# Issue order of short matmul runs on the tensor engine: chained priorities, and explicit waits before attention scores

A Trainium2 kernel in Tile, reviewed for correctness before it was run.

## The reference

~~~python
import jax, jax.numpy as jnp
from jax import lax
import numpy as np
D_MODEL = 1024
BATCH = 1
SEQ = 128
DEPTH = 1
DEC_BATCH = 1
DEC_SEQ = 512
PAST_LEN = 256
GRID_W = 64
WIN_H = 8
WIN_W = 16
HEAD_DIM = 64
A_HEADS = 8
A_WIDTH = A_HEADS * HEAD_DIM
R_HEADS = 4
R_KEY_DIM = 64
R_VAL_DIM = 64
R_WIDTH = R_HEADS * R_KEY_DIM
F_GROUPS = 4
F_GROUP_DIM = 64
F_WIDTH = F_GROUPS * F_GROUP_DIM
MIX_WIDTH = A_WIDTH + R_WIDTH + F_WIDTH
IN_COLS = 4 * A_WIDTH + 5 * R_WIDTH + 2 * F_WIDTH
CHUNK = 64
Q_BLOCK = 128
EPS = 1e-6
kernel_name = "hybrid_natten_hgrn2_fnet_diffusion_step"
def _rmsnorm(x, g):
    x32 = x.astype(jnp.float32)
    y = x32 * lax.rsqrt(jnp.mean(x32 * x32, axis=-1, keepdims=True) + EPS)
    return (y * g.astype(jnp.float32)).astype(x.dtype)
def _split_columns(p):
    sizes = [A_WIDTH] * 4 + [R_WIDTH] * 5 + [F_WIDTH] * 2
    out, start = [], 0
    for s in sizes:
        out.append(p[..., start:start + s])
        start += s
    return out
def _heads(t, n):
    return t.reshape(t.shape[:-1] + (n, t.shape[-1] // n))
def _context_attention(q, k, v):
    B, S, H, dh = q.shape
    nb = S // Q_BLOCK
    qb = q.reshape(B, nb, Q_BLOCK, H, dh).transpose(1, 0, 2, 3, 4)
    scale = dh ** -0.5
    def blk(qi):
        s = jnp.einsum('bqhd,bkhd->bhqk', qi, k).astype(jnp.float32) * scale
        p = jax.nn.softmax(s, axis=-1).astype(v.dtype)
        return jnp.einsum('bhqk,bkhd->bqhd', p, v)
    o = lax.map(blk, qb)
    return o.transpose(1, 0, 2, 3, 4).reshape(B, S, H, dh)
def _neighbourhood_attention(q, k, v, k_ctx, v_ctx, rpb):
    B, N, H, dh = q.shape
    rows = N // GRID_W
    kh = min(WIN_H, rows)
    qg = q.reshape(B, rows, GRID_W, H, dh)
    kg = k.reshape(B, rows, GRID_W, H, dh)
    vg = v.reshape(B, rows, GRID_W, H, dh)
    cols = jnp.arange(GRID_W)
    c0 = jnp.clip(cols - WIN_W // 2, 0, GRID_W - WIN_W)
    col_in = (cols[None, :] >= c0[:, None]) & (cols[None, :] < c0[:, None] + WIN_W)
    col_idx = jnp.clip(cols[None, :] - cols[:, None] + WIN_W - 1, 0, 2 * WIN_W - 2)
    scale = dh ** -0.5
    def one_row(r):
        r0 = jnp.clip(r - kh // 2, 0, rows - kh)
        q_r = lax.dynamic_index_in_dim(qg, r, axis=1, keepdims=False)
        k_r = lax.dynamic_slice_in_dim(kg, r0, kh, axis=1)
        v_r = lax.dynamic_slice_in_dim(vg, r0, kh, axis=1)
        row_idx = r0 + jnp.arange(kh) - r + WIN_H - 1
        bias = rpb[:, row_idx[:, None, None], col_idx[None]]
        s_lat = jnp.einsum('bqhd,bjkhd->bhqjk', q_r, k_r).astype(jnp.float32) * scale
        s_lat = s_lat + bias.transpose(0, 2, 1, 3)[None].astype(jnp.float32)
        s_lat = jnp.where(col_in[:, None, :], s_lat, -jnp.inf)
        s_ctx = jnp.einsum('bqhd,bphd->bhqp', q_r, k_ctx).astype(jnp.float32) * scale
        s = jnp.concatenate([s_lat.reshape(B, H, GRID_W, kh * GRID_W), s_ctx], axis=-1)
        p = jax.nn.softmax(s, axis=-1).astype(v.dtype)
        v_all = jnp.concatenate([v_r.reshape(B, kh * GRID_W, H, dh), v_ctx], axis=1)
        return jnp.einsum('bhqk,bkhd->bqhd', p, v_all)
    o = lax.map(one_row, jnp.arange(rows))
    return o.transpose(1, 0, 2, 3, 4).reshape(B, N, H, dh)
def _hgrn_gates(z, lb):
    log_f = jnp.logaddexp(jnp.log(lb), jnp.log1p(-lb) + jax.nn.log_sigmoid(z))
    k = (1.0 - lb) * jax.nn.sigmoid(-z)
    return log_f, k
def _hgrn_scan(q, k, v, log_f, s0):
    B, N, H, _ = q.shape
    nc = N // CHUNK
    def to_chunks(t):
        return t.reshape(B, nc, CHUNK, H, t.shape[-1]).transpose(1, 0, 3, 2, 4)
    causal = jnp.tril(jnp.ones((CHUNK, CHUNK), dtype=bool))
    def step(s, inp):
        qc, kc, vc, gc = inp
        G = jnp.cumsum(gc, axis=2)
        diff = G[:, :, :, None, :] - G[:, :, None, :, :]
        decay = jnp.exp(jnp.where(causal[:, :, None], diff, -jnp.inf))
        attn = jnp.einsum('bhtd,bhsd,bhtsd->bhts', qc, kc, decay)
        o = jnp.einsum('bhtd,bhde->bhte', qc * jnp.exp(G), s) + jnp.einsum('bhts,bhse->bhte', attn, vc)
        G_last = G[:, :, -1:, :]
        s_new = jnp.exp(G_last[:, :, 0, :])[..., None] * s + jnp.einsum(
            'bhsd,bhse->bhde', kc * jnp.exp(G_last - G), vc)
        return s_new, o
    s_fin, o = lax.scan(step, s0, (to_chunks(q), to_chunks(k), to_chunks(v), to_chunks(log_f)))
    o = o.transpose(1, 0, 3, 2, 4).reshape(B, N, H, v.shape[-1])
    return o, s_fin
def _hgrn_bidir(qr, zf, zb, ir, lb_f, lb_b, s0):
    f32 = jnp.float32
    q = jax.nn.silu(_heads(qr.astype(f32), R_HEADS))
    v = _heads(ir.astype(f32), R_HEADS)
    s0 = s0.astype(f32)
    lf_f, k_f = _hgrn_gates(_heads(zf.astype(f32), R_HEADS), lb_f.reshape(R_HEADS, R_KEY_DIM))
    lf_b, k_b = _hgrn_gates(_heads(zb.astype(f32), R_HEADS), lb_b.reshape(R_HEADS, R_KEY_DIM))
    flip = lambda t: t[:, ::-1]
    o_f, s_f = _hgrn_scan(q, k_f, v, lf_f, s0[:, 0])
    o_b, s_b = _hgrn_scan(flip(q), flip(k_b), flip(v), flip(lf_b), s0[:, 1])
    return o_f + flip(o_b), jnp.stack([s_f, s_b], axis=1)
def _fourier(u, w_f):
    B, N, _ = u.shape
    ug = u.astype(jnp.float32).reshape(B, N, F_GROUPS, F_GROUP_DIM)
    y = jnp.fft.fftn(ug, axes=(1, 3), norm='ortho').real.reshape(B, N, F_WIDTH).astype(u.dtype)
    return y @ w_f
def _trunk_layer(x, mod, g_pre, w_in, rpb, lb_f, lb_b, g_hgrn, w_fnet, w_out, g_post,
                 ctx_kv=None, ctx_state=None):
    shift, scale, gate = jnp.split(mod, 3, axis=-1)
    h = _rmsnorm(x, g_pre) * (1 + scale) + shift
    proj = h @ w_in
    qa, ka, va, ga, qr, zf, zb, ir, gr, uf, gf = _split_columns(proj)
    qa, ka, va = _heads(qa, A_HEADS), _heads(ka, A_HEADS), _heads(va, A_HEADS)
    B, N, _ = x.shape
    if ctx_kv is None:
        oa = _context_attention(qa, ka, va)
        s0 = jnp.zeros((B, 2, R_HEADS, R_KEY_DIM, R_VAL_DIM), jnp.float32)
    else:
        oa = _neighbourhood_attention(qa, ka, va, ctx_kv[0], ctx_kv[1], rpb)
        s0 = ctx_state
    o_r, s_fin = _hgrn_bidir(qr, zf, zb, ir, lb_f, lb_b, s0)
    o_r = _rmsnorm(o_r, g_hgrn.reshape(R_HEADS, R_VAL_DIM)).reshape(B, N, R_WIDTH).astype(x.dtype)
    o_f = _fourier(uf, w_fnet)
    mixed = jnp.concatenate([
        oa.reshape(B, N, A_WIDTH) * jax.nn.silu(ga),
        o_r * jax.nn.silu(gr),
        o_f * jax.nn.silu(gf)], axis=-1)
    out = mixed @ w_out
    x = x + gate * _rmsnorm(out, g_post)
    return x, ka, va, s_fin
def setup_inputs(seed: int = 0) -> dict:
    key = jax.random.key(seed)
    ks = jax.random.split(key, 17)
    nrm = jax.random.normal
    f32 = jnp.float32
    return {
        'x_prompt': nrm(ks[0], (BATCH, SEQ, D_MODEL), f32),
        'x_sample': nrm(ks[1], (DEC_BATCH, DEC_SEQ, D_MODEL), f32),
        'cache_attn_k': nrm(ks[2], (DEC_BATCH, DEPTH, PAST_LEN, A_HEADS, HEAD_DIM), f32),
        'cache_attn_v': nrm(ks[3], (DEC_BATCH, DEPTH, PAST_LEN, A_HEADS, HEAD_DIM), f32),
        'state_hgrn': 0.5 * nrm(ks[4], (DEC_BATCH, DEPTH, 2, R_HEADS, R_KEY_DIM, R_VAL_DIM), f32),
        'c': nrm(ks[5], (DEC_BATCH, D_MODEL), f32),
        'c_ctx': nrm(ks[6], (D_MODEL,), f32),
        'w_ada': 0.5 * D_MODEL ** -0.5 * nrm(ks[7], (DEPTH, D_MODEL, 3 * D_MODEL), f32),
        'b_ada': 0.02 * nrm(ks[8], (DEPTH, 3 * D_MODEL), f32),
        'g_pre': 1.0 + 0.02 * nrm(ks[9], (DEPTH, D_MODEL), f32),
        'w_in': D_MODEL ** -0.5 * nrm(ks[10], (DEPTH, D_MODEL, IN_COLS), f32),
        'rpb': 0.1 * nrm(ks[11], (DEPTH, A_HEADS, 2 * WIN_H - 1, 2 * WIN_W - 1), f32),
        'lb_logits': nrm(ks[12], (2, DEPTH, R_WIDTH), f32),
        'g_hgrn': 1.0 + 0.02 * nrm(ks[13], (DEPTH, R_WIDTH), f32),
        'w_fnet': F_WIDTH ** -0.5 * nrm(ks[14], (DEPTH, F_WIDTH, F_WIDTH), f32),
        'w_out': MIX_WIDTH ** -0.5 * nrm(ks[15], (DEPTH, MIX_WIDTH, D_MODEL), f32),
        'g_post': 1.0 + 0.02 * nrm(ks[16], (DEPTH, D_MODEL), f32),
    }
def reference(x_prompt, x_sample, cache_attn_k, cache_attn_v, state_hgrn, c, c_ctx,
              w_ada, b_ada, g_pre, w_in, rpb, lb_logits, g_hgrn, w_fnet, w_out, g_post):
    lb = jnp.cumsum(jax.nn.softmax(lb_logits.astype(jnp.float32), axis=1), axis=1)
    lb = jnp.maximum(lb - lb[:, :1], 0.0)
    yp, ys = x_prompt, x_sample
    new_k, new_v, new_s = [], [], []
    for l in range(DEPTH):
        params = (g_pre[l], w_in[l], rpb[l], lb[0, l], lb[1, l], g_hgrn[l], w_fnet[l], w_out[l], g_post[l])
        mod_ctx = jax.nn.silu(c_ctx) @ w_ada[l] + b_ada[l]
        yp, k_l, v_l, s_l = _trunk_layer(yp, mod_ctx, *params)
        new_k.append(k_l)
        new_v.append(v_l)
        new_s.append(s_l.astype(x_prompt.dtype))
        mod_lat = (jax.nn.silu(c) @ w_ada[l] + b_ada[l])[:, None, :]
        ys, _, _, _ = _trunk_layer(ys, mod_lat, *params,
                                   ctx_kv=(cache_attn_k[:, l], cache_attn_v[:, l]),
                                   ctx_state=state_hgrn[:, l])
    new_cache_k = jnp.stack(new_k, axis=1)
    new_cache_v = jnp.stack(new_v, axis=1)
    new_state_hgrn = jnp.stack(new_s, axis=1)
    return (yp, ys, new_cache_k, new_cache_v, new_state_hgrn)
_drawn_inputs = setup_inputs
def setup_inputs(seed=0):
    import zlib
    import numpy as np
    out = dict(_drawn_inputs(seed))
    spreads = {}
    factors = {'state_hgrn': 27.651,
     'g_pre': 2.856,
     'rpb': 8.0,
     'g_hgrn': 26.296,
     'g_post': 23.794,
     'cache_attn_k': 8.0,
     'cache_attn_v': 8.0}
    for name, (base, spread) in spreads.items():
        noise = np.random.default_rng([zlib.crc32(name.encode()), seed]).standard_normal(out[name].shape)
        drawn = base * np.exp(spread * noise) if base else spread * noise
        out[name] = __import__('jax').numpy.asarray(drawn.astype(out[name].dtype))
    for name, factor in factors.items():
        out[name] = (out[name] * factor).astype(out[name].dtype)
    return out
~~~

## The kernel before

This version passed the check below.

Parts that the change does not touch are left out, as marked.

~~~python
import numpy as np
from contextlib import ExitStack
import concourse.bass as bass
import concourse.tile as tile
from concourse import mybir
from concourse.masks import make_identity
from concourse._compat import with_exitstack
F32 = mybir.dt.float32
F32R = mybir.dt.float32r
U32 = mybir.dt.uint32
ACT = mybir.ActivationFunctionType
ALU = mybir.AluOpType
AX = mybir.AxisListType
PSUM = bass.MemoryType.PSUM
P = 128
D = 1024
KT = 8
NT = 640
EPS = 1e-6
LEVELS = [1, 2, 4, 8, 16, 32, 64]
BLOCKS = ["zf0", "zf1", "zb0", "qr0", "zb1", "qr1", "ir0", "ir1", "gr0", "gr1", "va0", "qa0", "ka0", "ga0", "gf0", "va1",
          "qa1", "ka1", "ga1", "gf1", "va2", "qa2", "ka2", "ga2", "ga3", "va3", "qa3", "ka3", "uf0", "uf1"]
TOKENS = ("ir",)
WB = {"raw": 2, "hi": 3, "lo": 3, "t": 18, "pe": 2, "o": 4, "cf": 3, "pb": 5, "pf": 3, "s": 8, "m": 4, "row": 2, "tbl": 1, "pT": 8, "vs": 2, "kc": 4}
RAW = ["vs", "pT", "pT", "pT"] * 4
EARLY = 3
FILL = "zb0 qr0 zb1 qr1 ir0 P0 P1 ga0 P2 gr0 gr1 ga1 P3 gf0 gf1 uf0 F0 ga2 ga3"
WG = 18
AHEAD = 2
LAT = {"row": 0.5, "h": 4.5, "lvl": 3.6, "z": 3.0, "pd": 4.5, "evac": 1.2, "kt": 1.2, "st": 3.0, "norm": 3.5,
       "prep": 5.0, "sm": 4.0, "pT": 1.6, "mx": 2.0}
IN_ORDER = False
TCKW = {"schedule_with_timeline_sim": True}
class Order:
    def __init__(self):
        self.now, self.streams, self.events = 0.0, [], {}
    def add(self, gen):
        self.streams.append([gen, self.now])
    def set(self, name, lat):
        self.events[name] = self.now + lat
    def until(self, t):
        return max(0.0, t - self.now)
    def run(self):
        while self.streams:
# ... lines 45 to 52 left out
            except StopIteration:
                self.streams.remove(s)
                continue
            s[1] = y if isinstance(y, str) else self.now + (y or 0.0)
@with_exitstack
def mixer_kernel(ctx: ExitStack, tc: tile.TileContext, A, O):
    nc = tc.nc
    sc, ve, gp, te, sy = nc.scalar, nc.vector, nc.gpsimd, nc.tensor, nc.sync
    cp = ctx.enter_context(tc.tile_pool(name="cp", bufs=1))
    big = ctx.enter_context(tc.tile_pool(name="big", bufs=1))
    wp = ctx.enter_context(tc.tile_pool(name="wp", bufs=1))
    tp = ctx.enter_context(tc.tile_pool(name="tp", bufs=WB["t"]))
    sp = ctx.enter_context(tc.tile_pool(name="sp", bufs=WB["s"]))
    ps = ctx.enter_context(tc.tile_pool(name="ps", bufs=8, space=PSUM))
    od = Order()
    NE, QE, KE, CE = ve, ve, ve, ve
# ... lines 69 to 72 left out
    def T(cols=NT, dt=F32, tag=""):
        return tp.tile([P, NT], dt, tag="t", name=nm("t" + tag))[:, :cols]
    def PE_():
        return tp.tile([P, 512], F32, tag="pe", name=nm("pe"), bufs=WB["pe"])
    def S(cols):
        if cols <= 16:
            return sp.tile([P, 16], F32, tag="s", name=nm("s"))[:, :cols]
        return sp.tile([P, 320], F32, tag="m", name=nm("m"), bufs=WB["m"])[:, :cols]
    def C():
        return sp.tile([P, 256], F32, tag="cf", name=nm("cf"), bufs=WB["cf"])
    def PB(tag="b"):
        return ps.tile([P, 512], F32, tag=tag, name=nm("pb"), bufs=WB["p" + tag])
    last_tr = [None]
    def mm(out, lhsT, rhs, start=True, stop=True):
        n, m = rhs.free_size(), lhsT.free_size()
        od.now += 1e-3 * (n * 0.4167 * 4 if rhs.dtype == F32 else max(n * 0.4167, m * 0.83)) + 2e-3
        return te.matmul(out, lhsT, rhs, start=start, stop=stop).ins
    def follow(chain, ins):
        if chain:
            tc.add_manual_dep(ins, chain[-1].name, mybir.DependencyInfo(mybir.DependencyClass.NoSync,
                                                                        mybir.DependencyReason.DATA), reason="turns")
        chain.append(ins)
    def tr(out, src):
        od.now += 0.107
        last_tr[0] = te.transpose(out, src, ident).ins
    def split(src, hi, lo, hi_eng=None, lo_eng=None):
        (sc.copy if hi_eng is None else hi_eng.tensor_copy)(hi, src)
        (ve if lo_eng is None else lo_eng).tensor_sub(lo, src, hi.bitcast(F32))
    ident = cp.tile([P, P], F32, tag="ident", name="ident")
    make_identity(nc, ident)
    def const(name, shape, dt=F32, dma=gp.dma_start):
        t = cp.tile([P, *shape], dt, tag=name, name=name)
        if name in A:
            dma(t, A[name])
        return t
    cc = const("cc", [KT, 2], dma=sy.dma_start)
    lbl = const("lbl", [2, 2], dma=sy.dma_start)
    bss = const("bss", [KT, 2])
    gpre = const("gpre", [KT])
    sel = const("sel", [2, P])
    RS = [slice(0, 64), slice(64, 128)]
    eps = cp.tile([P, 1], F32, tag="eps", name="eps")
    ve.memset(eps, EPS)
    lb, lb1 = const("lb", [2, 2]), const("lb1", [2, 2])
    ve.tensor_sub(lb, lbl, lbl)
    sc.activation(lb, lb, ACT.Exp)
    ve.reciprocal(lb1, lb)
    ve.tensor_mul(lb, lb, lb1)
    ve.tensor_sub(lb, lb, lb)
    ve.tensor_scalar_max(lb, lb, 0.0)
    ve.tensor_scalar(lb1, lb, -1.0, 1.0, op0=ALU.mult, op1=ALU.add)
    def rsqrt_mean(ss, n):
        sc.activation(ss, ss, ACT.Sqrt, bias=eps, scale=1.0 / n)
        ve.reciprocal(ss, ss)
    csil = const("csil", [KT, 32])
    gp.memset(csil, 0.0)
    sc.activation(csil[:, :, 0:2], cc, ACT.Silu)
    wdma, nb = [], [1]
    def load_raw(src, tag, shape=(KT, P)):
        t = (tp if tag == "vs" else wp).tile([P, *shape], F32, tag=tag, name=nm(tag), bufs=WB[tag])
        with tc.issue_after(wdma[-1]) if wdma else ExitStack():
            wdma.append(sy.dma_start(t, src).ins)
        return t
    def split_w(raw, lo_eng=None, shape=(KT, P), tags=("hi", "lo")):
        hi, lo = [wp.tile([P, *shape], F32R, tag=t, name=nm(t), bufs=WB[t]) for t in tags]
        split(raw, hi, lo, lo_eng=lo_eng)
        return hi, lo
    def load_w(src, lo_eng=None, shape=(KT, P), tags=("raw", "hi", "lo")):
        return split_w(load_raw(src, tags[0], shape), lo_eng, shape, tags[1:])
    def load(t, src):
        with tc.issue_after(wdma[-1]) if wdma else ExitStack():
            sy.dma_start(t, src)
    def mod_cols(out, w):
        t = od.now
        for k in range(KT):
            o = out[32 * (k % 4):32 * (k % 4) + 32, :]
            mm(o, csil[:, k, :], w[:, k, :], start=(k < 4), stop=(k >= 4))
        od.now = t + 0.45
    shift, G, rstd = const("shift", [KT, 2]), const("G", [KT, 2]), const("rstd", [5])
    hT = [big.tile([P, KT, NT], F32R, tag=f"hT{j}", name=f"hT{j}") for j in range(2)]
    xa, xb = [T(tag="xa") for _ in range(5)], [T(384, tag="xb") for _ in range(5)]
    def xcols(i, k):
        return (xa[i] if k < 5 else xb[i])[:, k % 5 * P:k % 5 * P + P]
    zf_w, zf_acc = [], [[PB("f"), PB("f")], [PB("f"), PB()]]
    def mm3(out, w, k, u, first, last):
        for a, (ww, hh) in enumerate(((w[0], 0), (w[0], 1), (w[1], 0))):
            mm(out, ww[:, k, :], hT[hh][:, k, 320 * u:320 * u + 320], start=(first and a == 0), stop=(last and a == 2))
    HF = (slice(0, 320), slice(320, 640))
    def load_x():
# ... lines 162 to 164 left out
    def scale_x():
        for i in range(5):
            ss2 = S(2)
            sc.activation(T(), xa[i], ACT.Square, accum_out=ss2[:, 0:1])
            ve.tensor_tensor_reduce(PE_()[:, 0:384], xb[i], xb[i], 1.0, 0.0, op0=ALU.mult, op1=ALU.add,
                                    accum_out=ss2[:, 1:2])
            ve.tensor_add(rstd[:, i:i + 1], ss2[:, 0:1], ss2[:, 1:2])
            rsqrt_mean(rstd[:, i:i + 1], D)
            ve.tensor_scalar(xa[i], xa[i], rstd[:, i:i + 1], 0.0, op0=ALU.mult, op1=ALU.add)
            ve.tensor_scalar(xb[i], xb[i], rstd[:, i:i + 1], 0.0, op0=ALU.mult, op1=ALU.add)
    def modulated(k, pm):
        h, px = T(), PB()
        for i in range(1, 5):
            tr(px[:, (i - 1) * P:i * P], xcols(i, k))
        sc.activation(h[:, P:NT], px, ACT.Identity, bias=shift[:, k, 1:2], scale=G[:, k, 1:2])
        tr(pm[:, 384:512], xcols(0, k))
        sc.activation(h[:, 0:P], pm[:, 384:512], ACT.Identity, bias=shift[:, k, 0:1], scale=G[:, k, 0:1])
        ve.tensor_copy(hT[0][:, k, :], h)
        ve.tensor_sub(hT[1][:, k, :], h, hT[0][:, k, :].bitcast(F32))
        od.set(f"h{k}", LAT["h"])
    def start_stream():
        load_x()
        raws, zraw = [], []
        def loads(k):
            for u in range(2):
                raws.append(load_raw(A["wss"][2 * k + u], RAW[2 * k + u]))
            if k < 2:
                zraw.append(load_raw(A["win"][k], "raw"))
        for k in range(EARLY):
            loads(k)
        scale_x()
        od.now = 11.0
        for k in range(KT):
            if k + EARLY < KT:
                loads(k + EARLY)
            row = sp.tile([P, 256], F32, tag="AC", name=nm("row"), bufs=2)
            pm = PB()
            for u in range(2):
                mod_cols(pm[:, u * P:(u + 1) * P], raws[2 * k + u])
            yield 0
            ve.tensor_copy(row, pm[:, 0:256])
            yield LAT["row"]
            for u in range(2):
                tr(pm[:, u * P:(u + 1) * P], row[:, u * P:(u + 1) * P])
            pt = S(4)
            ve.reduce_sum(pt, pm[:, 0:256].rearrange("p (u g r) -> p u r g", u=2, r=32)[:, :, 0:2, :], axis=AX.X)
            ve.tensor_scalar(G[:, k, :], pt[:, 0:2], bss[:, k, 0:1], 1.0, op0=ALU.add, op1=ALU.add)
            ve.tensor_scalar_mul(G[:, k, :], G[:, k, :], gpre[:, k:k + 1])
            ve.tensor_scalar_add(shift[:, k, :], pt[:, 2:4], bss[:, k, 1:2])
            modulated(k, pm)
            if k < 2:
                zf_w.append(split_w(zraw[k]))
            if k == 1:
                od.set("zw", 0.0)
# ... lines 219 to 232 left out
    od.add(zf_stream())
    def block(name, use, lo_eng=ve):
        w = load_w(A["win"][BLOCKS.index(name)], lo_eng)
        for u in range(2):
            acc = PB("bf"[u] if name == "zb0" else "f")[:, 0:320]
            for k in range(KT):
                if name == "zb0" and u == 0 and f"h{k}" not in od.events:
# ... lines 240 to 263 left out
    def query(p, z, u):
# ... lines 265 to 267 left out
        if u == 1:
            od.set(f"z{p}", LAT["z"])
    def by_token(src):
        pt = PB(), PB("f")
        for i in range(5):
            tr(pt[i // 4][:, i % 4 * P:i % 4 * P + P], src[:, i * P:(i + 1) * P])
        return [(slice(4 * j, 4 + j), pt[j][:, 0:(4, 1)[j] * P].rearrange("p (i e) -> p i e", e=P)) for j in range(2)]
    def token_blocks(name, use, tokens, lo_eng=ve):
        w = [load_w(A["win"][BLOCKS.index(name) + j], lo_eng) for j in range(2)]
        w = [[t.rearrange("p a b -> p (a b)").rearrange("p (k e) -> p k e", e=256) for t in ww] for ww in w]
        for i0, n in ((0, 2), (2, 2), (4, 1)):
            acc = PB("f")[:, 0:256 * n].rearrange("p (i e) -> p i e", e=256)
            for i in range(n):
                for k in range(KT):
                    for a, (hh, part) in enumerate(((0, 0), (1, 0), (0, 1))):
                        mm(acc[:, i, :], tokens(hT[hh][:, k, :], i0 + i), w[k // 4][part][:, k % 4, :],
                           start=(k == 0 and a == 0), stop=(k == KT - 1 and a == 2))
                    if k % 2 and k < KT - 1:
                        yield 0
            use(acc, i0, n)
            yield 0
        for _ in range(2):
            od.set(f"block{nb[0]}", 0.0)
            nb[0] += 1
    def value_blocks():
        for p in range(2):
            vr[p] = T().rearrange("p (i e) -> p i e", e=P)
        def use(z, i0, n):
            for p in range(2):
                sc.copy(vr[p][:, i0:i0 + n, :], z[:, :, p * P:(p + 1) * P])
        yield from token_blocks("ir0", use, lambda t, i: t[:, i * P:(i + 1) * P], ve)
        od.set("v", 1.0)
    mx, branch = [None] * 8, [None] * 8
    def mixed(j, gate=None, result=None):
        if gate is not None:
            mx[j] = gate
        if result is not None:
            branch[j] = result
        if mx[j] is not None and branch[j] is not None:
            branch[j](mx[j])
            od.set(f"m{j}", LAT["mx"])
    late = {}
    def late_consts():
        yield "zf"
        late["masks"] = sp.tile([P, 8, P], U32, tag="masks", name="masks", bufs=1)
# ... lines 313 to 324 left out
    def recurrence(p):
# ... lines 326 to 333 left out
        ve.tensor_mul(qk, qk, q)
        AL = wp.tile([P, 2, 4, P], F32, tag="pT", name=nm("AL"), bufs=WB["pT"])
        AC = sp.tile([P, 2, P], F32, tag="AC", name=nm("AC"), bufs=2)
        def unit(i, hh):
            return AC[:, hh, :] if i == 4 else AL[:, hh, i, :]
        def level(KB, QB, li):
            mk = late["masks"][:, li, :].unsqueeze(1)
            for i0, i1 in ((0, 4), (4, 5)):
                pa = [PB(), PB()]
                t, chain = od.now, []
                for i in range(i0, i1):
                    for hh in (1, 0):
                        ins = mm(pa[hh][:, (i - i0) * P:(i - i0 + 1) * P], KB[RS[hh], i * P:(i + 1) * P],
                                 QB[RS[hh], i * P:(i + 1) * P])
                        follow(chain, ins)
                od.now = 0.5 * (t + od.now)
                for hh in range(2):
                    out = AL[:, hh] if i0 == 0 else AC[:, hh:hh + 1, :]
                    src = pa[hh][:, :(i1 - i0) * P].rearrange("p (a t) -> p a t", t=P)
                    if li == 0:
                        sc.copy(out, src)
                    else:
                        ve.copy_predicated(out, mk.to_broadcast([P, i1 - i0, P]), src)
        for li, h in enumerate(LEVELS):
            QB, KB = T(), T()
            QB1, QB2 = halves(QB, h)
            KB1, KB2 = halves(KB, h)
            qf1, qf2 = halves(qf, h)
            qb1, qb2 = halves(qb, h)
# ... lines 363 to 374 left out
            if li == 0:
                Tf, Tb = S(320), S(320)
            else:
                Tf, Tb = f1, b1
            ve.tensor_mul(Tf, f1, f2)
            ve.tensor_mul(Tb, b1, b2)
            yield (LAT["lvl"] if li else 2.5)
            level(KB, QB, li)
        pd = PB()
        for i in range(5):
            mm(pd[:, 2 * i:2 * i + 2], qk[:, i * P:(i + 1) * P], late["bones"])
        dg = S(10)
        ve.tensor_scalar_mul(dg, pd[:, 0:10], 0.5)
# ... lines 388 to 404 left out
        for d in range(2):
            Td = (Tf, Tb)[d]
            pst = PB()
            for a, i in enumerate([0] + order[d][:3]):
                mm(pst[:, a * P:(a + 1) * P], kt[d][:, a * P:(a + 1) * P], vr[p][:, i, :])
            fin = sp.tile([P, 64], F32, tag="fin", name=nm("fin"), bufs=2)
            for hh in range(2):
                ve.tensor_copy(fin[RS[hh], :], pst[RS[hh], 64 * hh:64 * hh + 64])
            sy.dma_start(O["o_st"][d, p], fin)
            sall = T(512)
            gp.memset(sall, 0.0)
            for a, i in enumerate(order[d]):
                for hh in range(2):
                    r = RS[hh]
                    cdst = slice(a * P + 64 * hh, a * P + 64 * hh + 64)
                    if a == 0:
                        gp.tensor_copy(sall[r, cdst], late["st"][r, p, d, :])
                    else:
                        ip = order[d][a - 1]
                        cs = slice((a - 1) * P + 64 * hh, (a - 1) * P + 64 * hh + 64)
# ... lines 425 to 429 left out
        for i in range(5):
            o = po[i // 4][:, i % 4 * P:i % 4 * P + P]
            if i > 0:
                mm(o, qf[:, i * P:(i + 1) * P], Sst[0][i], start=True, stop=False)
                mm(o, qb[:, i * P:(i + 1) * P], Sst[1][i], start=False, stop=False)
            for hh in range(2):
                mm(o[:, 64 * hh:64 * hh + 64], unit(i, hh), vr[p][:, i, 64 * hh:64 * hh + 64], start=(i == 0), stop=(i == 0 or hh == 1))
        os_, sq, ss = T(), T(), S(10)
        sc.copy(os_[:, 0:512], po[0])
        sc.copy(os_[:, 512:NT], po[1][:, 0:P])
        sc.activation(sq, os_, ACT.Square)
        ve.reduce_sum(ss, sq.rearrange("p (a e) -> p a e", e=64), axis=AX.X)
        rsqrt_mean(ss, 64)
        ve.tensor_mul(os_.rearrange("p (a e) -> p a e", e=64), os_.rearrange("p (a e) -> p a e", e=64), bc(ss, 64))
        yield LAT["norm"]
        def result(g):
            gv = g.rearrange("p (i e) -> p i e", e=P)
            for sl, src in by_token(os_):
                ve.tensor_mul(gv[:, sl, :], src, gv[:, sl, :])
        mixed(4 + p, result=result)
        yield 0
    GATE = {"gr": 4, "ga": 0, "gf": 6}
    def gate_block(name):
        j = GATE[name[:2]] + int(name[2])
        g = T(tag="g")
        def use(z, u):
            twice_silu(g[:, HF[u]], z)
            if u == 0:
                return
            if j in (4, 5):
                ve.tensor_scalar(g, g, late["ghg"][:, j - 4:j - 3], 0.5, op0=ALU.mult, op1=ALU.mult)
            mixed(j, gate=g)
        yield from block(name, use)
    att = [None] * 4
    def attention_blocks(p):
        tbl = sp.tile([P, 2, 2, 256], F32, tag="tbl", name=nm("tbl"), bufs=WB["tbl"])
        kf, kcf = T(tag="k"), C()
        vcf = C().rearrange("p (j e) -> p j e", e=P)
        load(kcf, A["kc"][p])
        load(vcf, A["vc"][:, :, p * P:(p + 1) * P])
        load(tbl, A["tbl"][p])
        vT, q = T(), T(tag="q")
        qs = [T(tag="qs", dt=F32R) for _ in range(2)]
        ks = [T(tag="ks", dt=F32R) for _ in range(2)]
        kcs = [sp.tile([P, 256], F32R, tag="kc", name=nm("kc"), bufs=WB["kc"]) for _ in range(2)]
        vs = tp.tile([P, 2, 7, P], F32R, tag="vs", name=nm("vs"), bufs=WB["vs"])
        att[p] = (tbl, qs, ks, kcs, vs)
        RW = slice(0, 3), slice(3, 8)
        def latent(z, u):
# ... lines 479 to 485 left out
        def use_q(z, u):
# ... lines 487 to 493 left out
            if u == 0:
                return
            split(q, *qs, ve, QE)
        def use_k(z, u):
            if u == 0:
# ... lines 499 to 502 left out
            if u == 0:
                return
            split(kf, *ks, ve, KE)
            od.set(f"a{p}", LAT["prep"])
        yield from block(f"va{p}", use_v)
        q_gen = block(f"qa{p}", use_q)
        yield next(q_gen)
        yield next(q_gen)
        vp = by_token(vT)
        for hh in range(2):
            for sl, src in vp + [(slice(5, 7), vcf)]:
                split(src[:, :, RS[hh]], vs[:, hh, sl, RS[hh]], vs[:, hh, sl, RS[1 - hh]])
        split(kcf, *kcs, ve, CE)
        yield 0
        yield from q_gen
        yield from block(f"ka{p}", use_k)
    def attention(p):
        yield f"a{p}"
        tbl, qs, ks, kcs, vs = att[p]
        def scores(outs, qt, keys, chain):
            cols, t = slice(qt * P, (qt + 1) * P), od.now
            for n, (a, b) in enumerate(((0, 0), (0, 1), (1, 0))):
                for hh in (1, 0):
                    follow(chain, mm(outs[hh], qs[a][RS[hh], cols], keys(b)[RS[hh]], start=(n == 0), stop=(n == 2)))
            od.now = 0.5 * (t + od.now)
        os_ = tp.tile([P, NT], F32, tag="o", name=nm("o"), bufs=WB["o"])
        def softmax_context():
            pss, pes = [PB(), PB()], []
            scores([t[:, 0:P] for t in pss], 0, lambda b: ks[b][:, 0:P], [])
            for hh in range(2):
                m, pe = S(4), PE_()
                ve.reduce_max(m[:, 0:1], pss[hh][:, 0:P], axis=AX.X)
                ve.tensor_scalar_mul(m[:, 1:2], m[:, 0:1], -1.0)
                sc.activation(pe[:, 0:P], pss[hh][:, 0:P], ACT.Exp, bias=m[:, 1:2], accum_out=m[:, 2:3])
                ve.reciprocal(m[:, 2:3], m[:, 2:3])
                NE.tensor_scalar(pe[:, :P], pe[:, :P], m[:, 2:3], 0.5, op0=ALU.mult, op1=ALU.mult)
                pes.append(pe)
            return pes
        def latent_keys(b, qt):
            if qt < 3:
                return ks[b][:, P + qt * P:P + qt * P + 256]
            return ks[b][:, P:NT].rearrange("p (j t) -> p j t", t=P)[:, 0:4:3, :]
        def softmax_latent(qt):
            pss, pes, chain = [PB(), PB()], [], []
            scores([t[:, 256:512] for t in pss], 1 + qt, lambda b: kcs[b], chain)
            scores([t[:, 0:256] for t in pss], 1 + qt, lambda b: latent_keys(b, qt), chain)
            for hh in range(2):
                m, pe, sb, ss = S(4), PE_(), S(256), pss[hh]
                ve.reduce_max(m[:, 0:1], ss[:, 256:512], axis=AX.X)
                ve.tensor_tensor_reduce(sb, ss[:, 0:256], tbl[:, int(qt == 3), hh, :], 1.0, m[:, 0:1],
                                        op0=ALU.add, op1=ALU.max, accum_out=m[:, 1:2])
                ve.tensor_scalar_mul(m[:, 1:2], m[:, 1:2], -1.0)
                sc.activation(pe[:, 256:512], ss[:, 256:512], ACT.Exp, bias=m[:, 1:2], accum_out=m[:, 3:4])
                sc.activation(pe[:, 0:256], sb, ACT.Exp, bias=m[:, 1:2], accum_out=m[:, 2:3])
                ve.tensor_add(m[:, 2:3], m[:, 2:3], m[:, 3:4])
                ve.reciprocal(m[:, 2:3], m[:, 2:3])
                NE.tensor_scalar(pe, pe, m[:, 2:3], 0.5, op0=ALU.mult, op1=ALU.mult)
                pes.append(pe)
            return pes
        def evac(out, src, r, o):
            sc.copy(out, src[o, :])
            ve.tensor_add(out, src[r, :], out)
        def context_rest(hh, pe):
            r, o = RS[hh], RS[1 - hh]
            ptr = PB()
            tr(ptr[:, 0:P], pe[:, 0:P])
            pc = [sp.tile([P, P], F32R, tag="pc", name=nm("pc"), bufs=2) for _ in range(2)]
            split(ptr[:, 0:P], pc[0], pc[1])
            tr_c = last_tr[0]
            yield LAT["pT"]
            last_tr[0] = tr_c
            for a in range(2):
                mm(ptr[:, P:2 * P], vs[:, hh, 0, :], pc[a], start=(a == 0), stop=(a == 1))
            evac(os_[r, 0:P], ptr[:, P:2 * P], r, o)
        def transposes(qt, pe, pT):
            ptr = PB()
            for g in range(4):
                gd = 1 - g if (qt == 1 and g < 2) else g
                tr(ptr[:, gd * P:(gd + 1) * P], pe[:, g * P:(g + 1) * P])
            for b in range(2):
                split(ptr[:, b * 256:b * 256 + 256].rearrange("p (g t) -> p g t", t=P),
                      pT[b][0][:, :, qt, :], pT[b][1][:, :, qt, :])
        def weighted(hh, pT):
            r, o = RS[hh], RS[1 - hh]
            po = PB()
            n = 0
            for kt_ in (5, 6, 1, 2, 3, 4):
                for a in range(2):
                    if kt_ >= 5:
                        out, mv = po, pT[1][a][:, kt_ - 5, :, :].rearrange("p q t -> p (q t)")
                    elif kt_ == 1:
                        out, mv = po.rearrange("p (q t) -> p q t", t=P)[:, 0:4:3, :], pT[0][a][:, 0, 0:4:3, :]
                    else:
                        j = kt_ - 2
                        out = po[:, j * P:(j + 2) * P]
                        mv = pT[0][a][:, (1, 0, 1)[j], j:j + 2, :].rearrange("p q t -> p (q t)")
                    mm(out, vs[:, hh, kt_, :], mv, start=(n == 0), stop=(n == 11))
                    n += 1
            evac(os_[r, P:NT], po, r, o)
        pTs = [None, None]
        pend, done = [], []
        def finish_unit(u):
            qt, pes, t = u
            if od.until(t) > 0:
                yield od.until(t)
            for hh in range(2):
                if qt == 4:
                    yield from context_rest(hh, pes[hh])
                else:
                    if qt == 0:
                        pTs[hh] = [[wp.tile([P, 2, 4, P], F32R, tag="pT", name=nm("pT"), bufs=WB["pT"])
                                    for _ in range(2)] for _ in range(2)]
                    transposes(qt, pes[hh], pTs[hh])
                    yield 0
            done.append(last_tr[0])
        for n, qt in enumerate((0, 1, 2, 3, 4)):
            with tc.issue_after(done[n - AHEAD]) if n >= AHEAD else ExitStack():
                pes = softmax_context() if qt == 4 else softmax_latent(qt)
            pend.append((qt, pes, od.now + LAT["sm"]))
            yield 0
            if len(pend) == AHEAD:
                yield from finish_unit(pend.pop(0))
                yield 0
        yield LAT["pT"]
        for hh in range(2):
            weighted(hh, pTs[hh])
# ... lines 629 to 643 left out
    def fourier_blocks():
        cs64 = sp.tile([P, 2, P], F32, tag="cs", name=nm("cs"), bufs=1)
# ... lines 646 to 648 left out
        for u in range(2):
            uT[u] = [T(dt=F32R) for _ in range(2)]
            yield from block(f"uf{u}", lambda z, h, u=u: split(z, *[t[:, HF[h]] for t in uT[u]]))
        for g in range(2):
            WCS[g] = [T(512, dt=F32R) for _ in range(2)]
            pw = PB("f")
            for a in range(2):
                mm(pw[:, a * 256:(a + 1) * 256], cs64[:, a, :], wfi[:, g * 256:(g + 1) * 256])
            sc.mul(WCS[g][0], pw, 0.5)
            ve.scalar_tensor_tensor(WCS[g][1], pw, 0.5, WCS[g][0].bitcast(F32), op0=ALU.mult, op1=ALU.subtract)
        yield LAT["evac"]
    def fourier():
        Z = [None] * 5
        for i in range(5):
            pz = PB("f")
            for g in range(2):
                for a, (au, aw) in enumerate(((0, 0), (0, 1), (1, 0))):
                    mm(pz, uT[g][au][:, i * P:(i + 1) * P], WCS[g][aw], start=(g == 0 and a == 0), stop=(g == 1 and a == 2))
            Z[i] = T(512)
            sc.copy(Z[i], pz)
# ... lines 669 to 677 left out
        H = [None] * 4
# ... lines 679 to 687 left out
        for u in range(2):
            pf = PB("f"), PB("f")
            for j in (4, 1, 3, 2, 0):
                src = Z[0] if j == 4 else H[j]
                for a in range(2):
                    mm(pf[j // 4][:, j % 4 * P:j % 4 * P + P], src[:, a * 256 + u * P:a * 256 + (u + 1) * P], dft[a][:, j * P:(j + 1) * P],
                       start=(a == 0), stop=(a == 1))
            def result(t, pf=pf):
# ... lines 696 to 701 left out
    def gate_vectors():
        selr = cp.tile([P, 2, P], F32R, tag="selr", name="selr")
        gp.tensor_copy(selr, sel)
        for q in range(8):
# ... lines 706 to 708 left out
            if q % 4 == 0:
                gbias = T(512), T(512)
                for t, name in zip(gbias, ("bgate", "gpost")):
                    load(t, A[name][hf * 512:hf * 512 + 512].partition_broadcast(P))
                if True:
                    if q == 0:
                        gc = sp.tile([P, 2, 512], F32, tag="masks", name="gc", bufs=1)
                    gg[0][hf], gg[1][hf] = gc[:, hf, :], T(512)
                else:
                    gg[0][hf], gg[1][hf] = T(512), T(512)
            if q % 2 == 0:
                rows = [sp.tile([P, 256], F32R, tag="AC", name=nm("row"), bufs=2) for _ in range(2)]
            pm, es = PB("f"), slice(q % 2 * P, q % 2 * P + P)
            mod_cols(pm[:, 0:P], w)
            split(pm[:, 0:P], *[t[:, es] for t in rows])
            if q % 2 == 0:
                continue
            yield 1.0
            pg, cs = PB("f"), slice(q % 4 * P - P, q % 4 * P + P)
            for d in range(2):
                for a in range(2):
                    mm(pg[:, d * 256:d * 256 + 256], selr[:, d, :], rows[a], start=(a == 0), stop=(a == 1))
            for d in range(2):
                g = gg[d][hf][:, cs]
                ve.tensor_add(g, pg[:, d * 256:d * 256 + 256], gbias[0][:, cs])
                ve.tensor_mul(g, g, gbias[1][:, cs])
    mh = [None] * KT
    kord = (4, 5, 0, 1, 6, 7, 2, 3)
    def out_mm(po, w, i, k, first, last):
        for a, (pw, hh) in enumerate(((0, 0), (0, 1), (1, 0))):
            mm(po, mh[k][hh][:, i * P:(i + 1) * P], w[pw], start=(first and a == 0), stop=(last and a == 2))
    def out_units(hf, late):
        units = {}
        for kk in (2, 0, 1, 3):
            w = load_w(A["wout"][hf, kk], shape=(2, 512), tags=("raw", "pT", "pT") if kk in late else ("raw", "hi", "lo"))
            for j in range(2):
                units[2 * kk + j] = (w[0][:, j, :], w[1][:, j, :])
        return units
    pos = [[None, None] for _ in range(5)]
    def out_first():
        for k in kord[:2]:
            t = tp.tile([P, 2, NT], F32R, tag="vs", name=nm("mh"), bufs=WB["vs"])
            mh[k] = [t[:, j, :] for j in range(2)]
        mh[kord[2]] = [tp.tile([P, NT], F32R, tag="o", name=nm("mh"), bufs=WB["o"]) for _ in range(2)]
        rest = [big.tile([P, KT, NT], F32R, tag=f"hT{j}", name=f"mh{j}") for j in range(2)]
        for k in kord[3:]:
            mh[k] = [t[:, k, :] for t in rest]
        units = out_units(0, (3,))
        banks = [PB() for _ in range(4)]
        for n, k in enumerate(kord):
            yield f"m{k}"
            split(mx[k], *mh[k])
            yield 1.8
            for i in range(4):
                out_mm(banks[i], units[k], i, k, n == 0, n == KT - 1)
                yield 0
        banks.append(PB("b" if WB["pb"] > 4 else "f"))
        for n, k in enumerate(kord):
            out_mm(banks[4], units[k], 4, k, n == 0, n == KT - 1)
        for i in range(5):
            pos[i][0] = banks[i]
        yield 0
    def out_second():
# ... lines 772 to 776 left out
        for i in range(5):
            w = 512 if i < 4 else 256
            ssb, r = S(4), S(1)
            pieces = [(pos[i][0], 0, slice(0, 512))]
            y = [T(512), T(512)]
            def piece(j):
                po, u, cs = pieces[j]
                sc.activation(T(512)[:, cs], po[:, 0:cs.stop - cs.start], ACT.Square, accum_out=ssb[:, j:j + 1])
                if cs.stop == 512 and u == 1:
                    sc.activation(r, ssb[:, j:j + 1], ACT.Sqrt, bias=r, scale=1.0 / D)
                else:
                    ve.tensor_scalar(r, ssb[:, j:j + 1], 1.0 / D, r if j else EPS, op0=ALU.mult, op1=ALU.add)
                ve.tensor_mul(y[u][:, cs], po[:, 0:cs.stop - cs.start], gg[int(i > 0)][u][:, cs])
            piece(0)
            for c in range(0, 512, w):
                po, cs = PB("f"), slice(c, c + w)
                pieces.append((po, 1, cs))
                for n, k in enumerate(kord):
                    out_mm(po[:, 0:w], [t[:, cs] for t in units[k]], i, k, n == 0, n == KT - 1)
# ... lines 796 to 802 left out
    def fill():
        yield "h4"
        for step in FILL.split():
            if step == "|":
                yield 0
                continue
            n, p = step[:2], int(step[-1])
            if n == "zb":
                yield from block(step, lambda z, u: gate(p, 1, z, u), ve)
            elif n == "qr":
                yield from block(step, lambda z, u: query(p, z, u), ve)
            elif n == "ir":
                yield from value_blocks()
# ... lines 816 to 821 left out
            elif n == "F0":
                od.streams.insert(0, [fourier(), od.now])
            else:
                yield from gate_block(step)
        yield from out_first()
# ... lines 827 to 839 left out
def pe_in_order(tc):
    prev = None
    for ins in tc.nc.cur_bb.bb.instructions:
        if ins.engine == mybir.EngineType.PE:
            if prev is not None:
                tc.add_manual_dep(ins, prev.name, mybir.DependencyInfo(mybir.DependencyClass.NoSync,
                                                                       mybir.DependencyReason.DATA), reason="order")
            prev = ins
def _consts():
    f = np.float32
# ... lines 850 to 874 left out
def _bias_index():
# ... lines 876 to 878 left out
    for t in range(2):
        if t == 0:
            qc = 8 + np.arange(16)
            kcol = np.stack([np.arange(16), 16 + np.arange(16)])
        else:
            qc = np.concatenate([56 + np.arange(8), np.arange(8)])
            kcol = np.stack([np.arange(16), 48 + np.arange(16)])
        qr_ = np.repeat(np.arange(8), 16)
        qc_ = np.tile(qc, 8)
        kr_ = np.tile(np.repeat(np.arange(8), 16), 2)
        kc_ = np.concatenate([np.tile(kcol[0], 8), np.tile(kcol[1], 8)])
# ... lines 890 to 893 left out
    return ri, ci, ok
def _blocks(w, cols):
    return w[:, cols].reshape(KT, P, len(cols)).transpose(1, 0, 2)
def prepare(inp):
# ... lines 898 to 931 left out
_OUTS = {"o_y": (NT, D), "o_k": (4, P, P), "o_v": (4, P, P), "o_st": (2, 2, P, 64)}
# ... lines 933 to 938 left out
def kernel(**inputs):
# ... lines 940 to 943 left out
    A = {k: nc.dram_tensor(k, v.shape, mybir.dt.from_np(v.dtype), kind="ExternalInput").ap() for k, v in arrays.items()}
    O = {k: nc.dram_tensor(k, s, F32, kind="ExternalOutput").ap() for k, s in _OUTS.items()}
# ... lines 946 to 950 left out
~~~

## The change

The change keeps each short run of matmuls together on the tensor engine: the modulation columns, the recurrence levels and the attention scores. The first matmul of a run competes at normal priority, and every later one is issued at high priority behind its predecessor. Before a unit's score run starts, its first matmul waits for the exponentials of the unit two back and for the latest split of transposed probabilities. The PSUM banks the run needs should then be free, so the run should not stall in the middle.

~~~diff
--- before.py
+++ after.py
@@ -86,9 +86,14 @@
     def mm(out, lhsT, rhs, start=True, stop=True):
         n, m = rhs.free_size(), lhsT.free_size()
         od.now += 1e-3 * (n * 0.4167 * 4 if rhs.dtype == F32 else max(n * 0.4167, m * 0.83)) + 2e-3
         return te.matmul(out, lhsT, rhs, start=start, stop=stop).ins
-    def follow(chain, ins):
+    def run_mm(chain, *args, after=(), **kw):
+        with tc.high_priority() if chain else ExitStack():
+            ins = mm(*args, **kw)
+        for a in () if chain else after:
+            tc.add_manual_dep(ins, a.name, mybir.DependencyInfo(mybir.DependencyClass.Sync, mybir.DependencyReason.DATA),
+                              reason="banks")
         if chain:
             tc.add_manual_dep(ins, chain[-1].name, mybir.DependencyInfo(mybir.DependencyClass.NoSync,
                                                                         mybir.DependencyReason.DATA), reason="turns")
         chain.append(ins)
@@ -96,9 +101,9 @@
         od.now += 0.107
         last_tr[0] = te.transpose(out, src, ident).ins
     def split(src, hi, lo, hi_eng=None, lo_eng=None):
         (sc.copy if hi_eng is None else hi_eng.tensor_copy)(hi, src)
-        (ve if lo_eng is None else lo_eng).tensor_sub(lo, src, hi.bitcast(F32))
+        return (ve if lo_eng is None else lo_eng).tensor_sub(lo, src, hi.bitcast(F32)).ins
     ident = cp.tile([P, P], F32, tag="ident", name="ident")
     make_identity(nc, ident)
     def const(name, shape, dt=F32, dma=gp.dma_start):
         t = cp.tile([P, *shape], dt, tag=name, name=name)
@@ -141,13 +146,12 @@
         return split_w(load_raw(src, tags[0], shape), lo_eng, shape, tags[1:])
     def load(t, src):
         with tc.issue_after(wdma[-1]) if wdma else ExitStack():
             sy.dma_start(t, src)
-    def mod_cols(out, w):
+    def mod_cols(out, w, chain):
         t = od.now
         for k in range(KT):
-            o = out[32 * (k % 4):32 * (k % 4) + 32, :]
-            mm(o, csil[:, k, :], w[:, k, :], start=(k < 4), stop=(k >= 4))
+            run_mm(chain, out[32 * (k % 4):32 * (k % 4) + 32, :], csil[:, k, :], w[:, k, :], start=(k < 4), stop=(k >= 4))
         od.now = t + 0.45
     shift, G, rstd = const("shift", [KT, 2]), const("G", [KT, 2]), const("rstd", [5])
     hT = [big.tile([P, KT, NT], F32R, tag=f"hT{j}", name=f"hT{j}") for j in range(2)]
     xa, xb = [T(tag="xa") for _ in range(5)], [T(384, tag="xb") for _ in range(5)]
@@ -199,9 +203,9 @@
                 loads(k + EARLY)
             row = sp.tile([P, 256], F32, tag="AC", name=nm("row"), bufs=2)
             pm = PB()
             for u in range(2):
-                mod_cols(pm[:, u * P:(u + 1) * P], raws[2 * k + u])
+                mod_cols(pm[:, u * P:(u + 1) * P], raws[2 * k + u], [])
             yield 0
             ve.tensor_copy(row, pm[:, 0:256])
             yield LAT["row"]
             for u in range(2):
@@ -342,11 +346,10 @@
                 pa = [PB(), PB()]
                 t, chain = od.now, []
                 for i in range(i0, i1):
                     for hh in (1, 0):
-                        ins = mm(pa[hh][:, (i - i0) * P:(i - i0 + 1) * P], KB[RS[hh], i * P:(i + 1) * P],
-                                 QB[RS[hh], i * P:(i + 1) * P])
-                        follow(chain, ins)
+                        run_mm(chain, pa[hh][:, (i - i0) * P:(i - i0 + 1) * P], KB[RS[hh], i * P:(i + 1) * P],
+                               QB[RS[hh], i * P:(i + 1) * P])
                 od.now = 0.5 * (t + od.now)
                 for hh in range(2):
                     out = AL[:, hh] if i0 == 0 else AC[:, hh:hh + 1, :]
                     src = pa[hh][:, :(i1 - i0) * P].rearrange("p (a t) -> p a t", t=P)
@@ -460,8 +463,10 @@
                 ve.tensor_scalar(g, g, late["ghg"][:, j - 4:j - 3], 0.5, op0=ALU.mult, op1=ALU.mult)
             mixed(j, gate=g)
         yield from block(name, use)
     att = [None] * 4
+    last_split = [None]
+    readers = [[], []]
     def attention_blocks(p):
         tbl = sp.tile([P, 2, 2, 256], F32, tag="tbl", name=nm("tbl"), bufs=WB["tbl"])
         kf, kcf = T(tag="k"), C()
         vcf = C().rearrange("p (j e) -> p j e", e=P)
@@ -518,23 +523,25 @@
         yield from block(f"ka{p}", use_k)
     def attention(p):
         yield f"a{p}"
         tbl, qs, ks, kcs, vs = att[p]
-        def scores(outs, qt, keys, chain):
+        def scores(outs, qt, keys, chain, after=()):
             cols, t = slice(qt * P, (qt + 1) * P), od.now
             for n, (a, b) in enumerate(((0, 0), (0, 1), (1, 0))):
                 for hh in (1, 0):
-                    follow(chain, mm(outs[hh], qs[a][RS[hh], cols], keys(b)[RS[hh]], start=(n == 0), stop=(n == 2)))
+                    run_mm(chain, outs[hh], qs[a][RS[hh], cols], keys(b)[RS[hh]], start=(n == 0), stop=(n == 2), after=after)
             od.now = 0.5 * (t + od.now)
         os_ = tp.tile([P, NT], F32, tag="o", name=nm("o"), bufs=WB["o"])
         def softmax_context():
             pss, pes = [PB(), PB()], []
-            scores([t[:, 0:P] for t in pss], 0, lambda b: ks[b][:, 0:P], [])
+            scores([t[:, 0:P] for t in pss], 0, lambda b: ks[b][:, 0:P], [], readers[-2] + [a for a in last_split if a])
+            readers.append([])
             for hh in range(2):
                 m, pe = S(4), PE_()
                 ve.reduce_max(m[:, 0:1], pss[hh][:, 0:P], axis=AX.X)
                 ve.tensor_scalar_mul(m[:, 1:2], m[:, 0:1], -1.0)
-                sc.activation(pe[:, 0:P], pss[hh][:, 0:P], ACT.Exp, bias=m[:, 1:2], accum_out=m[:, 2:3])
+                readers[-1].append(sc.activation(pe[:, 0:P], pss[hh][:, 0:P], ACT.Exp, bias=m[:, 1:2],
+                                                 accum_out=m[:, 2:3]).ins)
                 ve.reciprocal(m[:, 2:3], m[:, 2:3])
                 NE.tensor_scalar(pe[:, :P], pe[:, :P], m[:, 2:3], 0.5, op0=ALU.mult, op1=ALU.mult)
                 pes.append(pe)
             return pes
@@ -543,17 +550,19 @@
                 return ks[b][:, P + qt * P:P + qt * P + 256]
             return ks[b][:, P:NT].rearrange("p (j t) -> p j t", t=P)[:, 0:4:3, :]
         def softmax_latent(qt):
             pss, pes, chain = [PB(), PB()], [], []
-            scores([t[:, 256:512] for t in pss], 1 + qt, lambda b: kcs[b], chain)
+            scores([t[:, 256:512] for t in pss], 1 + qt, lambda b: kcs[b], chain, readers[-2] + [a for a in last_split if a])
+            readers.append([])
             scores([t[:, 0:256] for t in pss], 1 + qt, lambda b: latent_keys(b, qt), chain)
             for hh in range(2):
                 m, pe, sb, ss = S(4), PE_(), S(256), pss[hh]
                 ve.reduce_max(m[:, 0:1], ss[:, 256:512], axis=AX.X)
                 ve.tensor_tensor_reduce(sb, ss[:, 0:256], tbl[:, int(qt == 3), hh, :], 1.0, m[:, 0:1],
                                         op0=ALU.add, op1=ALU.max, accum_out=m[:, 1:2])
                 ve.tensor_scalar_mul(m[:, 1:2], m[:, 1:2], -1.0)
-                sc.activation(pe[:, 256:512], ss[:, 256:512], ACT.Exp, bias=m[:, 1:2], accum_out=m[:, 3:4])
+                readers[-1].append(sc.activation(pe[:, 256:512], ss[:, 256:512], ACT.Exp, bias=m[:, 1:2],
+                                                 accum_out=m[:, 3:4]).ins)
                 sc.activation(pe[:, 0:256], sb, ACT.Exp, bias=m[:, 1:2], accum_out=m[:, 2:3])
                 ve.tensor_add(m[:, 2:3], m[:, 2:3], m[:, 3:4])
                 ve.reciprocal(m[:, 2:3], m[:, 2:3])
                 NE.tensor_scalar(pe, pe, m[:, 2:3], 0.5, op0=ALU.mult, op1=ALU.mult)
@@ -579,10 +588,10 @@
             for g in range(4):
                 gd = 1 - g if (qt == 1 and g < 2) else g
                 tr(ptr[:, gd * P:(gd + 1) * P], pe[:, g * P:(g + 1) * P])
             for b in range(2):
-                split(ptr[:, b * 256:b * 256 + 256].rearrange("p (g t) -> p g t", t=P),
-                      pT[b][0][:, :, qt, :], pT[b][1][:, :, qt, :])
+                last_split[0] = split(ptr[:, b * 256:b * 256 + 256].rearrange("p (g t) -> p g t", t=P),
+                                      pT[b][0][:, :, qt, :], pT[b][1][:, :, qt, :])
         def weighted(hh, pT):
             r, o = RS[hh], RS[1 - hh]
             po = PB()
             n = 0
@@ -718,9 +727,9 @@
                     gg[0][hf], gg[1][hf] = T(512), T(512)
             if q % 2 == 0:
                 rows = [sp.tile([P, 256], F32R, tag="AC", name=nm("row"), bufs=2) for _ in range(2)]
             pm, es = PB("f"), slice(q % 2 * P, q % 2 * P + P)
-            mod_cols(pm[:, 0:P], w)
+            mod_cols(pm[:, 0:P], w, [])
             split(pm[:, 0:P], *[t[:, es] for t in rows])
             if q % 2 == 0:
                 continue
             yield 1.0
~~~

## The check

The check is the build for the chip, then a run in the instruction-level simulator with its race detector on. The run must end, and the outputs must be finite and agree with the reference within bounds. The ways it can end:

A. it passes
B. a data race: two accesses to the same memory (SBUF, PSUM or DRAM) that nothing orders, a PSUM bank conflict among them
C. a semaphore race: a wait that different increments can meet, or an increment or clear that is not ordered with a wait and can change what the wait sees
D. deadlock or hang: instructions wait on each other for ever, whether the build finds the cycle, the simulator stops, or the run times out
E. NaN or inf turns up in an output or on the way
F. wrong values: finite, but they differ from the reference by more than the check allows
G. a read of memory that was never written or still holds another tile's data, or an access out of bounds
H. the build refuses the kernel: no space, an operand or instruction that the hardware rules do not allow, or a check of the builder such as low-precision accumulation
I. the chip stops the program with an error

## The review, before the run

The arithmetic is untouched. `run_mm` calls the same `mm` with the same operands and flags, and `mod_cols` still ends with `od.now = t + 0.45`. `od.now` therefore evolves as before, and the generators emit instructions in the same order. Only priorities and dependency edges change, so the main risk is a cycle.

**Edge direction.** `tc.add_manual_dep(ins, a.name, ...)` has the same form as the old `follow`: the new matmul depends on an older instruction. Every entry of `after` was traced earlier, so the plain graph has no cycle. The remaining danger is a cycle through tile slots.

**Which units are named.** `readers` starts as `[[], []]` and `readers[-2]` is read before the append. Units 0 and 1 of the first pair get nothing, and unit n gets the Exps of n-2. `last_split` at that point is unit n-2's split, because `pend` still holds n-1. Across pairs, unit 0 gets the Exps and split of the previous pair's qt=3. The second `scores` call has a non-empty chain, so `after` is skipped there.

**Slots of `pe` (2).** Code order is already tight here. Unit n+1 writes two `pe` tiles before unit n's transposes are traced, so Exp(n+1) must wait for T(n). The new edges are M(n) after Exp(n-2) and S(n-2). S(n-2) needs T(n-2), which needs Exp(n-2). Exp(n-1) also needs T(n-2). Nothing leads back to M(n). Using `readers[-1]` would have tied units more tightly; -2 does not close a loop.

**PSUM tag `b` (5 banks).** `pss` of n-1 takes two banks and `ptr` of n-2 up to two. The new wait holds `pss` of n back until that split is done, so pressure falls. In `level` and `scores` the second bank of a pair is first written by a high-priority matmul. It follows the first directly in code and by the chain, so the tag's write order is kept.

**Tag `pT` (8), the least trusted place.** Unit 0's splits first-write all eight tiles, 2 heads × 2 × 2. Unit 2's first score matmul now waits for the last of those splits. If a recurrence's `AL`, also tag `pT`, were still live, that split would wait for it. The recurrence's later `b` tiles would queue behind unit 2's scores, and that would deadlock.

By the `LAT` figures, a recurrence needs roughly 46 µs after `z1` until `AL` is last read. `ir0` plus `P0` is about 33 µs of PE time, shared with two recurrences, plus `prep` 5. Attention 0 thus starts at about 51 µs and its unit 2 at about 57 µs. The margin is positive but estimated, because the driver lines are not shown. For later pairs, `weighted` of the previous pair precedes in code if pairs run one after another, which the block spacing suggests.

**Tags `tbl` and `vs`.** The `tbl` load for the next pair waits on this pair's readers, but no split or Exp of this pair needs that load, and `vs` has two slots. Safe.

**`mod_cols` accumulation.** The first four matmuls use `start`, one per 32-partition quadrant, and the next four accumulate. All eight are chained in code order, and Tile also orders same-bank accesses within the tile. The u=1 run's bit clearing comes after u=0 is finished. Safe.

**PSUM bank conflicts.** Each tile is one bank. Writes and reads stay ordered by Tile's tracking, and the manual edges add to it. NoSync is used only PE to PE, where matmuls complete in order. The cross-engine edges are Sync.

**Semaphores.** Tile generates them all; the change adds no hand-written increment or wait.

**Builder.** `split` now returns `.ins` of the subtract, and other callers ignore it. `.ins` is taken on an activation as it already is on matmul, transpose and DMA. `tc.high_priority()` and `DependencyClass.Sync` must exist; this is a small risk.

**Numerics and uninitialised reads.** No operand, shape, dtype or start/stop flag changed.

Chances: A 76%, B 3%, C 2%, D 12%, E 1%, F 2%, G 1%, H 3%, I 0%.

Forecast: A.

## The result

The version passed the check. It also gave the right result on a Trainium2 chip.

## Which parts matter

Each of these was run through the same check:

- the change without its part at lines 536 to 547 (from `sc.activation(pe[:, 0:P], pss[hh][:, 0:P], ACT.Exp, bias=m[:, 1:2], ac`) of the kernel before: passed the check

## Why

The change alters issue order and waits only, and the pass shows that none of the orders it adds closes a cycle here. `run_mm` passes `*args, **kw` unchanged to `mm`, so operands and `start`/`stop` flags stay as they were. `od.now` also advances as before.

**Direction of the edges.** Every entry of `after` was traced before the matmul that waits for it. `readers[-2]` is read before `readers.append([])`, so on the first pair units 0 and 1 receive the two empty starting lists and unit 2 receives unit 0's recorded Exps, the `ss[:, 256:512]` one of each head. At that point `last_split` holds unit 0's split, because `finish_unit(pend.pop(0))` has just run for it while unit 1 is still in `pend`. Had the context scores, or the first of the two latent score calls, named its own unit's Exps, the wait would close on itself: those Exps read the banks these matmuls write. That variant was not run.

**Slots.** The two `pe` slots already force unit n's transposes before unit n+1's second-head Exp, so waiting on unit n-2 adds no way back to the waiter through that tag.

The tighter place is tag `pT`. Unit 0's splits first-write eight tiles, which is all of its slots, and a recurrence's `AL` uses the same tag.

Take a recurrence whose `AL` is traced before those splits and whose later `pa` banks are traced after unit 2's `pss`. The split waits for the slot `AL` holds, unit 2's scores wait for the split, and the `pa` banks wait their turn behind `pss` in tag `b`. The pass shows that this cycle does not arise here. It does not show how near it is.

**Accumulation within a bank.** `softmax_latent` puts two groups in each bank: columns 256:512, then 0:256. The Trainium skill, page "PSUM — Partial Sum Buffer", says a starting matmul clears the written-bits of the whole bank in the quadrants it writes. The second group must therefore not start before the first has finished.

One `chain` is passed to both `scores` calls, so all twelve matmuls of a unit issue in code order, and Tile's same-bank ordering within a tile demands the same for each head's bank. A priority cannot override a dependency. The heads alternate with `for hh in (1, 0)` and write separate banks.

In `mod_cols` the four starting matmuls each open another 32-partition quadrant and the next four add to them. The chain fixes that order. A fresh chain is used for each `u`, so the order between the two halves of `pm` rests on Tile's tracking alone.

**Class of the edges.** Tensor-engine to tensor-engine edges are `NoSync`, which is enough to fix issue order on one engine, where matmuls complete in program order. The edges to a scalar-engine Exp and a vector-engine subtract are `Sync`. `NoSync` there would have lost the intended wait; by the reading above, Tile's own semaphores would still guard the data. Not run.

**What the run with a part left out decides.** Without lines 536 to 547, the latent units have no explicit wait and open no `readers` list, and the context Exps are not recorded. It still passed. The latent waits are thus not needed to pass this check; their stated purpose is the schedule. What remained in that run, including Tile's tracking, the chains, the high priority and the context unit's wait on `last_split`, was enough for the check and was not taken apart further.

Not settled: whether the high priority or the context wait alone could be dropped, how wide the `pT` margin is, and whether the change saves time. No timing is shown.

## On a chip

A simulator pass leaves open whether the order also holds under the chip's own timing, where by the Trainium skill, page "PSUM — Partial Sum Buffer", a bank collision raises an error and a lost accumulation bit gives wrong numbers with no error. Here the version also gave the right result on a Trainium2 chip; how many runs that covers is not shown.

## The review in hindsight

The forecast of A was right. The deciding step was tracing which units the waits name: "`readers[-2]` is read before the append", with `last_split` still at unit n-2. Together with "Every entry of `after` was traced earlier", that reduced the main risk to slot cycles. The `pT` cycle was then worked out as a real possibility and judged unlikely on estimated times, with the driver lines not shown.

There is one real gap. The review treats the wait on unit n-2 as wholly new for n ≥ 2. The line `with tc.issue_after(done[n - AHEAD]) if n >= AHEAD else ExitStack():` already put those scores behind the transpose recorded when unit n-2 finished. If that is the unit's own transpose, it reads `pe` after the Exps, and only the wait on the split is new. A `yield 0` before `done.append(last_tr[0])` means it may be another stream's transpose, so the overlap is not strict. Noting this would have shrunk the set of new edges to check, though the wait on the split, on which the `pT` cycle turns, would have remained.

## What to carry to other kernels

When a change adds only priorities and manual edges, first check that each edge points to an instruction traced earlier. Then follow every new wait through the slot counts of the tags its producer writes, looking for a holder whose release lies behind the waiter. Where two accumulation groups share a PSUM bank in the same quadrant, check that the second's starting matmul cannot come before the first ends. A run with some of the explicit waits removed tells whether that check needs them, not whether they could matter elsewhere; here the check passed without the latent ones.
